# A change to a kernel

A Trainium2 kernel in raw Bass. Each change is traced through the code before it is run; then its result is given, and at the end why.

## The inputs

From the reference program:

~~~python
D_MODEL = 1024
BATCH = 1
SEQ = 1024
DEPTH = 1
DEC_BATCH = 8
DEC_SEQ = 1
PAST_LEN = 2048
PAGE_SIZE = 128
H_A = 4
HD_A = 64
G_B = 4
CHUNK_B = 128
W_B = 256
H_C = 4
HD_C = 64
DILATED_PAIRS = ((128, 1), (512, 4), (2048, 16))
WINDOW_C = 2048
N_BUCKETS = 32
MAX_DIST = 2048
POOL_WINDOWS = (2, 4, 8, 16)
G_D = 4
C_D = 64
POOL_BUF = 15
N_BRANCH = 4
MIX_W = 256
Q_BLOCK = 128
D_IN = 3 * H_A * HD_A + H_A + 2 * W_B + 3 * H_C * HD_C + G_D * C_D
N_EXPERTS = 16
N_GROUPS = 4
TOP_K = 2
D_EXPERT = 256
ALPHA = (2 * DEPTH) ** 0.25
BETA = (8 * DEPTH) ** -0.25
LN_EPS = 1e-5
NEG_INF = -1e30
kernel_name = 'hybrid_fox_gmlp_dilated_pool_moe_step'
~~~

The reference program's inputs, by name, type and shape:

~~~text
x_prompt: float32 [1, 1024, 1024]
x_sample: float32 [8, 1, 1024]
cache_k_a: float32 [1, 160, 128, 4, 64]
cache_v_a: float32 [1, 160, 128, 4, 64]
cache_logf_a: float32 [1, 160, 128, 4]
state_k_c: float32 [1, 8, 2048, 4, 64]
state_v_c: float32 [1, 8, 2048, 4, 64]
state_pool_d: float32 [1, 8, 15, 256]
page_table: int32 [8, 16]
w_in: float32 [1, 1024, 2308]
b_forget: float32 [1, 4]
sgu_ln_g: float32 [1, 256]
sgu_ln_b: float32 [1, 256]
w_spatial: float32 [1, 4, 128, 128]
b_spatial: float32 [1, 4, 128]
t5_table: float32 [32, 4]
w_pool: float32 [1, 4, 64, 64]
pool_scale: float32 [1, 256]
w_gate: float32 [1, 1024, 4096]
b_gate: float32 [1, 4, 1024]
w_branch: float32 [1, 4, 256, 1024]
w_out: float32 [1, 1024, 1024]
ln1_g: float32 [1, 1024]
ln1_b: float32 [1, 1024]
w_router: float32 [1024, 16]
b_router: float32 [16]
w1: float32 [1, 16, 1024, 256]
w3: float32 [1, 16, 1024, 256]
w2: float32 [1, 16, 256, 1024]
ln2_g: float32 [1, 1024]
ln2_b: float32 [1, 1024]
~~~

## The kernel

This version passes the check below. Parts that the changes do not touch are left out, as marked.

~~~python
import math
from contextlib import ExitStack
import numpy as np
import concourse.bass as bass
from concourse import mybir
F32 = mybir.dt.float32
F32R = mybir.dt.float32r
I32 = mybir.dt.int32
U32 = mybir.dt.uint32
ALU = mybir.AluOpType
ACT = mybir.ActivationFunctionType
AX = mybir.AxisListType
P = 128
D = 1024
KD = D // P
SEQ = 1024
NT = SEQ // P
NB = 8
TOK = SEQ + NB
# ... lines 20 to 24 left out
W = 256
# ... lines 26 to 37 left out
TBW = SEQ + P
WM = D + W
# ... lines 40 to 49 left out
def build(nc, a):
    ctx = ExitStack()
    with ctx:
        names = [0]
        BASE = 16512
        def at(off, shape, dt=F32):
            names[0] += 1
            return ctx.enter_context(placed(nc, f"b{names[0]}_{off}", shape, dt, BASE + off))
        sems = {}
# ... lines 59 to 65 stand in the diff
        }
        def S(name):
            name = GOES_ON.get(name, (name, 0))[0]
            if name not in sems:
                sems[name] = ctx.enter_context(nc.semaphore(name))
            return sems[name]
        def N(name, count):
            return GOES_ON[name][1] + count
        TOKB = KD * TOK * 4
        XT, OT, MT, RING = 0, TOKB, 2 * TOKB, 3 * TOKB
        RINGB = TOKB + 8192
        QK = RING + RINGB
        VR = QK + 16384
# ... lines 79 to 82 left out
        oT = at(OT, [P, 4, 2, TOK])
        mT = at(MT, [P, KD, TOK])
        w_ring = at(RING, [P, 2, KD, 512])
        p_T = at(RING + TOKB, [P, 2, SEQ])
        uv = at(QK, [P, NT + 1, 512])
        qT = at(QK, [P, 2, SEQ])
        kT = at(QK + 8192, [P, 2, SEQ])
# ... lines 90 to 104 left out
        p_sb = at(o, [P, 2, SEQ]); PSB = o; o += 8192
# ... lines 106 to 124 left out
        assert BASE + o <= 229368, BASE + o
        o = MT
# ... lines 127 to 135 left out
        kc = at(RING + TOKB, [P, 2, 3, W])
# ... lines 137 to 152 left out
        assert o <= RING, (o, RING)
        kq = [at(OT + (2 + u) * (TOKB // 4), [P, 8, W]) for u in range(2)]
        oh_rev = at(OT, [NBUCK + 1, TBW])
        tb_src = at(OT + 4608, [P, 4, TBW])
        oh_dec = at(OT + 23040, [NBUCK + 1, 4, P])
        t5 = at(OT + 25088, [NBUCK + 1, H])
        bands = at(PSB, [P, 4, 3, P])
        wpb = at(PSB + 6144, [P, 2, P])
        dT = at(RING, [P, 2, TOK])
        sd = at(PSB + 7168, [P, W])
        spool = at(RING + 16384, [P, 16, W])
        ps = ctx.enter_context(nc.psum_tensor("ps", [P, 8, 512], F32))
# ... lines 165 to 171 left out
        used = [0, 0]
        for br in range(2):
            for qt, _h in items:
                PT_USES[br].append(tuple(used))
                used[0] += 1
                used[1] += qt >= 4
                used[0] += _h == 1 and qt > 0
            used[0] += 1
            OUT_DONE.append(used[0])
# ... lines 181 to 192 left out
        oH, oL = at(QK, [P, 4, 2, TOK], F32R), at(OT, [P, 4, 2, TOK], F32R)
        wg, wL = at(BI + 4608, [P, 2, WM + 1]), at(BI + 4608, [P, 2, WM + 1], F32R)
        wH = [at(RING + TOKB, [P, WM], F32R), at(PSB, [P, WM], F32R)]
        assert BI + 4608 + 8 * (WM + 1) <= TMP and 8 * WM // 2 + 512 <= 8192
# ... lines 197 to 200 left out
        DX = D + 4
        wo_raw = [at(OT, [P, KD, 512]), at(XT, [P, KD, 512])]
        wo_lo = [at(OT, [P, KD, 512], F32R), at(XT, [P, KD, 512], F32R)]
        wo_hi = [at(QK, [P, KD, 512], F32R), at(XT + 16384, [P, KD, 512], F32R)]
        mL = at(MT, [P, KD, TOK], F32R)
        mring = at(QK + 16384, [P, 3, KD, P], F32R)
        ln1 = [at(TMP, [P, D]), at(NAT, [P, D])]
        wr = at(PSB + 4 * WM, [P, KD, NE])
        acc = at(RING, [P, NT + 1, DX])
        xin = at(OT + 16384, [P, 2, D])
        x1T = at(OT + 24576, [P, KD, P])
        cmp = at(OT + 28672, [P, 20, 4, 4])
        cmp16 = at(OT + 28672, [P, OVER, NE])
        FREE = QK + 28672
        w13_raw = [at(o, [P, 4, 512]) for o in (FREE, FREE + 8192, XT, QK + 8192)]
# ... lines 216 to 228 stand in the diff
        ln2 = at(FREE, [P, 2, D])
        junk = at(OT, [P, D])
        zeros = at(PSB + 4 * WM + 512, [P, DX // 2])
        CLEARED = 16 * 2 * (SLOTS // (2 * P))
        assert SLOTS // (2 * P) == 4 * (KD // 2) and 4 * WM + 512 + 2 * DX <= 8192
        rt = {}
        o = TMP + 4096
        for nm, shape, dt in (("before", [P, P], F32), ("ones2", [P, P], F32), ("valid", [P, 9], F32), ("tileno", [P, OVER], F32),
                              ("brow", [P, 16], F32), ("first", [P, 16], F32), ("base", [P, 16], F32), ("token", [P, 9], F32)):
# ... lines 238 to 240 left out
        assert o <= TMP + SW * 4
        o = PSB
# ... lines 243 to 245 left out
        assert o <= PSB + 4 * WM
        o = PSB + 4 * WM + 512
        for nm in ("near", "far", "tmp", "tmp2"):
            rt[nm] = at(o, [P, 9, 16])
            o += 576
        assert o <= PSB + 8192
        o = RING + (NT + 1) * DX * 4
# ... lines 253 to 257 left out
            rt[nm] = at(o, shape, dt)
            o += 4 * int(np.prod(shape[1:]))
            o += -o % 32
        st12 = at(o, [P, 2, 6]); o += 64
        mv2 = at(o, [P, 2]); o += 32
# ... lines 263 to 268 stand in the diff
        for j in range(NE - 8):
            QUEUE += [NE + over_order[j], j + 8]
        QUEUE += [NE + j for j in over_order[NE - 8:]]
        NQ = len(QUEUE)
        assert sorted(QUEUE) == list(range(NE + OVER))
        def emit_sp2(sp):
            def merge_weights(first, last):
                with sp.Fori(first // 2, last // 2) as i:
                    for u in range(2):
                        w0 = sp.snap(i * 2 + (1 + u), min_val=1, max_val=4 * KD)
                        src = a["w_merge"][bass.ds(i * 2 + u, 1)].rearrange("a p n -> (a p) n")
                        sp.wait_ge(S("merge_free"), w0)
                        sp.dma_start(wg[:, u, :], src).then_inc(S(f"wg{u}"), 16)
# ... lines 282 to 286 left out
            sp.dma_start(ln1[0][:], a["ln1_g"].to_broadcast([P, D])).then_inc(S("wo"), 16)
            sp.dma_start(ln1[1][:], a["ln1_b"].to_broadcast([P, D])).then_inc(S("wo"), 16)
            merge_weights(26, 32)
            for nm in ("before", "valid", "tileno", "first", "base", "token"):
# ... lines 291 to 299 left out
            for k in range(2):
                sp.dma_start(wo_raw[1][:, 4 * k:4 * k + 4, :], a["w_out"][:, 4 * k:4 * k + 4, 512:D]).then_inc(S(f"wo1_{k}"), 16)
            xs = a["xs"].rearrange("(t p) c -> t p c", p=P)
            used = {}
            def slots_of(q):
                if QUEUE[q] < NE:
                    return xs[QUEUE[q]]
                t = sp.snap(used[q] * QUEUE[q], min_val=0, max_val=NE + OVER - 1)
                return xs[bass.ds(t, 1)].rearrange("o p c -> (o p) c")
            def expert(q):
                if QUEUE[q] < NE:
                    return a["w13"][QUEUE[q]], a["w2"][QUEUE[q]]
                j = QUEUE[q] - NE
                e = sp.value_load(rt["tei"][0:1, j:j + 1], min_val=0, max_val=NE - 1)
                return (a["w13"][bass.ds(e, 1)].rearrange("a p n -> (a p) n"),
                        a["w2"][bass.ds(e, 1)].rearrange("a p n -> (a p) n"))
            def load_w13(m, src):
                half = m % 2
                sp.dma_start(w13_raw[m % 4][:].rearrange("p k n -> p (k n)"), src[:, half * 2048:(half + 1) * 2048],
                             cond=used.get(m // 2)).then_inc(S(f"w13_{m % 4}"), 16)
            def load_w2(q, src):
                sp.dma_start(w2[q % 3][:].rearrange("p k n -> p (k n)"), src, cond=used.get(q)).then_inc(S(f"w2_{q % 3}"), 16)
            def load_rows(q):
                if q >= 2:
                    sp.wait_ge(S("xl"), N("xl", 2 * (q - 1)))
                if QUEUE[q] >= NE:
                    j = QUEUE[q] - NE
                    used[q] = sp.value_load(rt["tei"][0:1, OVER + j:OVER + j + 1], min_val=0, max_val=1)
                    sp.wait_ge(S("scat_far"), 16 * 2 * (NT + 1))
                sp.dma_start(xg[:, q % 2, :], slots_of(q), cond=used.get(q)).then_inc(S(f"xg{q % 2}"), 16)
            def store_x1(s):
# ... lines 331 to 333 left out
                sp.dma_start(a["yd"][t * P:t * P + r, :], acc[0:r, s, 0:D]).then_inc(S("xd"), 16)
# ... lines 335 to 339 left out
                load_x(s)
                if s >= 3:
                    store_x1(s - 3)
            sp.wait_ge(S("y1"), NT + 1)
            load_w13(2, a["w13"][1])
            load_w13(3, a["w13"][1])
            sp.wait_ge(S("z"), NT + 1)
            load_w2(0, a["w2"][0])
            load_w2(2, a["w2"][2])
            for s in range(NT - 2, NT + 1):
                store_x1(s)
            sp.wait_ge(S("mask"), len(BATCHES))
            sp.wait_ge(S("lg"), NT + 1)
            sp.wait_ge(S("scat"), 16 * 2 * (NT + 1))
            load_rows(0)
            load_rows(1)
            sp.wait_ge(S("w13l"), N("w13l", 1))
            load_w13(4, a["w13"][2])
            sp.wait_ge(S("routed"), 1)
            load_w2(1, a["w2"][1])
            load_rows(2)
            sp.wait_ge(S("w13l"), N("w13l", 2))
            load_w13(5, a["w13"][2])
            for q in range(NQ):
                if q + 3 < NQ:
                    load_rows(q + 3)
                    src13, src2 = expert(q + 3)
                    for m in (2 * q + 6, 2 * q + 7):
                        sp.wait_ge(S("w13l"), N("w13l", m - 3))
                        load_w13(m, src13)
                if q + 3 < NQ:
                    sp.wait_ge(S("down"), N("down", q + 1))
                    load_w2(q + 3, src2)
            sp.wait_ge(S("w13l"), N("w13l", 2 * NQ))
            sp.wait_ge(S("hid"), N("hid", 2 * NQ))
            sp.dma_start(ln2[:, 0, :], a["ln2_g"].to_broadcast([P, D])).then_inc(S("ln2"), 16)
            sp.dma_start(ln2[:, 1, :], a["ln2_b"].to_broadcast([P, D])).then_inc(S("ln2"), 16)
            for u in range(2):
                sp.wait_ge(S(f"ys{u}"), 16 * (NQ // 2))
            for s in range(NT + 1):
                t = WORDER[s]
                r = rows(t)
                sp.dma_start(acc[0:r, s, 0:D], a["yd"][t * P:t * P + r, :]).then_inc(S(f"yg{s}"), 16)
            for s in range(NT + 1):
# ... lines 384 to 386 left out
                sp.dma_start(dst, acc[0:rows(t), s, 0:D]).then_inc(S("out"), 16)
# ... lines 388 to 393 left out
        def emit_pe2(pe, mm, tr):
            def mm3(out, hi, lo, mhi, mlo, start, stop):
                mm(out, hi, mhi, start=start, stop=False)
                mm(out, hi, mlo, start=False, stop=False)
                return mm(out, lo, mhi, start=False, stop=stop)
            for n in range(4):
                if n:
                    pe.wait_ge(S("os"), N("os", n))
                with pe.Fori(0, KD // 2) as i:
                    for u in range(2):
                        pe.wait_ge(S("wsplit"), i * 4 + (16 * n + 2 * u + 2))
                        hi, lo = wH[u], wL[:, u, :]
                        for c in range(3):
                            s = ((u + c) % 2) * 2
                            tk = slice(c * CH, (c + 1) * CH)
                            pe.wait_ge(S("mp"), i * 6 + (24 * n + 3 * u + c + 1))
                            for k in range(KD):
                                w = slice(k * P, (k + 1) * P)
                                m = mm3(ps[:, s, 0:CH], hi[:, w], lo[:, w], xH[:, k, tk], xL[:, k, tk], k == 0, k == KD - 1)
# ... lines 413 to 415 left out
                            for f in range(2):
                                w = slice(D + f * P, D + (f + 1) * P)
                                m = mm3(ps[:, s + 1, 0:CH], hi[:, w], lo[:, w], oH[:, n, f, tk], oL[:, n, f, tk], f == 0, f == 1)
                            m.then_inc(S("mb"), 1)
            def y_half(s, n):
# ... lines 421 to 424 left out
                pe.wait_ge(S("mlo"), s + 1)
                if n == 0:
                    pe.wait_ge(S("wo0s"), 8)
                for k in range(KD):
                    if n == 1 and s == 0:
                        pe.wait_ge(S("wo1s"), k + 1)
                    m = mm3(ps[0:r, (s % 2) * 2 + n, :], mring[:, s % 3, k, 0:r], mL[:, k, t * P:t * P + r],
# ... lines 432 to 446 left out
            def logits(s):
                r = rows(WORDER[s])
                pe.wait_ge(S("x1T"), s + 1)
                for k in range(KD):
                    m = mm(ps[0:r, 6 + batch_of(s) % 2, s * NE:(s + 1) * NE], x1T[:, k, 0:r], wr[:, k, :],
                           start=(k == 0), stop=(k == KD - 1))
                m.then_inc(S("lg"), 1)
            def positions(b):
# ... lines 455 to 458 left out
                mm(ps[:, 6 + b % 2, 256:256 + w], rt["before"][:], m_, start=True, stop=True)
                mm(ps[:, 6 + b % 2, 384:384 + w], rt["ones2"][:], m_, start=True, stop=True).then_inc(S("pos"), 1)
# ... lines 461 to 487 left out
            def hidden(q):
# ... lines 489 to 491 left out
                for half in range(2):
# ... lines 493 to 495 left out
                    for k in range(4):
                        m = mm3(ps[:, u, :], xT_hi[u][:, 4 * half + k, :], xT_lo[u][:, 4 * half + k, :],
                                w13_hi[j][:, k, :], w13_lo[j][:, k, :], half + k == 0, half == 1 and k == 3)
                    m.then_inc(S("hid"), 1)
# ... lines 500 to 519 stand in the diff
            hidden(0)
            h_transposes(0)
            for q in range(NQ):
                if q + 1 < NQ:
                    hidden(q + 1)
                if q + 2 < NQ:
                    x_transposes(q + 2)
                down(q)
                if q + 1 < NQ:
                    h_transposes(q + 1)
        def emit_act2(act):
            act.wait_ge(S("zeroed"), 1)
            xs0 = a["xs"].rearrange("(g n p) (c d) -> g c p n d", p=P, n=2, c=2)
            z0 = zeros[:].rearrange("p (o d) -> p o d", o=1).to_broadcast([P, 2, DX // 2])
            for n in range(4):
                with act.Fori(0, KD // 2) as i:
                    for c in range(2):
                        act.dma_start(xs0[bass.ds(i + 4 * n, 1), c].rearrange("g p n d -> (g p) n d"), z0).then_inc(S("xs0"), 16)
                    for j in range(6):
# ... lines 539 to 541 left out
                        act.activation(sg[:, j % 2, :], ps[:, (j % 2) * 2, 0:CH], ACT.Sigmoid, bias=bias
                                       ).then_inc(S("sgd"), 1)
            def merged_high(s):
# ... lines 545 to 548 left out
                act.copy(mring[:, s % 3, :, 0:r], mT[:, :, t * P:t * P + r]).then_inc(S("mhi"), 1)
# ... lines 550 to 552 left out
            for k in range(KD):
                act.wait_ge(S(f"wo1_{k // 4}"), 16)
                act.copy(wo_hi[1][:, k, :], wo_raw[1][:, k, :]).then_inc(S("wo1h"), 1)
            merged_high(2)
            def evict_x1T(s):
# ... lines 558 to 561 left out
                act.copy(x1T[:, :, 0:r], ps[:, 4:6, :].rearrange("p a b -> p (a b)").rearrange("p (k r) -> p k r", r=P)[:, :, 0:r]
# ... lines 563 to 587 left out
            def w13_high(m):
# ... lines 589 to 591 left out
                act.copy(w13_hi[m % 3][:].rearrange("p k n -> p (k n)"), w13_raw[m % 4][:].rearrange("p k n -> p (k n)")
                         ).then_inc(S("w13h"), 1)
            def rows_high(q):
# ... lines 595 to 597 left out
                for half in range(2):
                    act.wait_ge(S("xtr"), N("xtr", 2 * q + half + 1))
                    act.copy(xT_hi[u][:, 4 * half:4 * half + 4, :].rearrange("p k r -> p (k r)"), ps[:, 4 + half, :]
                             ).then_inc(S("xh"), 1)
            def silu(q):
                act.wait_ge(S("hid"), N("hid", 2 * (q + 1)))
                if q >= 2:
                    act.wait_ge(S("h"), N("h", q - 1))
                act.activation(hs[:, q % 2, :], ps[:, q % 2, 0:FE], ACT.Silu).then_inc(S("hs"), 1)
            def h_evict(q):
# ... lines 608 to 614 stand in the diff
                act.wait_ge(S("xl"), N("xl", 2 * (q + 1)))
# ... lines 616 to 626 stand in the diff
            for q in range(NQ):
                if q + 2 < NQ:
                    w13_high(2 * q + 4)
                if q + 1 < NQ:
                    silu(q + 1)
                if q + 2 < NQ:
                    rows_high(q + 2)
                    w13_high(2 * q + 5)
# ... lines 635 to 640 stand in the diff
                f = fs[0:r, s % 4]
                if s >= 4:
                    act.wait_ge(S("y_ready"), s - 3)
                act.wait_ge(S(f"yg{s}"), 16)
                act.activation(junk[0:r, :], z, ACT.Identity, accum_out=f[:, 0:1]).then_inc(S("sums"), 1)
                act.wait_ge(S("sums"), 3 * s + 1)
                act.activation(f[:, 1:2], f[:, 0:1], ACT.Copy, scale=-1.0 / D).then_inc(S("sums"), 1)
# ... lines 648 to 650 left out
                act.activation(f[:, 3:4], f[:, 2:3], ACT.Sqrt, scale=1.0 / D, bias=epsb[0:r, :]).then_inc(S("sd"), 1)
        def emit_dve2(dve, link):
            dve.sem_inc(S("mp"), 2)
            def split_weights(g, wait, high_done):
                dve.wait_ge(S(f"wg{g}"), wait)
                dve.tensor_copy(wH[g][:], wg[:, g, 0:WM]).then_inc(S("wsplit"), 1)
                dve.wait_ge(S("wsplit"), high_done)
                dve.tensor_tensor(wL[:, g, 0:WM], wg[:, g, 0:WM], wH[g][:].bitcast(F32), ALU.subtract
                                  ).then_inc(S("wsplit"), 1)
            def split_out_weights(k, done):
                raw, hi, lo = (w[:, bass.ds(k, 1), :].rearrange("p a n -> p (a n)") for w in (wo_raw[0], wo_hi[0], wo_lo[0]))
                dve.wait_ge(S("wo0"), 32)
                dve.tensor_copy(hi, raw).then_inc(S("wo0h"), 1)
                dve.wait_ge(S("wo0h"), done)
                dve.tensor_tensor(lo, raw, hi.bitcast(F32), ALU.subtract).then_inc(S("wo0s"), 1)
            def merge_weight(i, n, u, last):
                ch = i * 2 + u
                for c in range(3):
                    dst = mT[:, bass.ds(ch, 1), c * CH:(c + 1) * CH].rearrange("p a n -> p (a n)")
                    dve.wait_ge(S("sgd"), i * 6 + (24 * n + 3 * u + c + 1))
# ... lines 671 to 686 left out
            link(dve.tensor_tensor(oL[:, 0], oT[:, 0], oH[:, 0].bitcast(F32), ALU.subtract))
# ... lines 688 to 700 left out
            def merged_low(s):
# ... lines 702 to 705 left out
                dve.tensor_tensor(mL[:, :, t * P:t * P + r], m, mring[:, s % 3, :, 0:r].bitcast(F32), ALU.subtract).then_inc(S("mlo"), 1)
# ... lines 707 to 712 left out
            dve.tensor_copy(acc[:, :, D + 3], rt["token"][:])
# ... lines 714 to 716 left out
            for k in range(KD):
                dve.wait_ge(S("wo1h"), k + 1)
                dve.tensor_tensor(wo_lo[1][:, k, :], wo_raw[1][:, k, :], wo_hi[1][:, k, :].bitcast(F32), ALU.subtract
# ... lines 720 to 722 left out
            def normed(s):
# ... lines 724 to 726 left out
                z = acc[0:r, s, 0:D]
# ... lines 728 to 738 left out
                link(dve.scalar_tensor_tensor(z, z, mv2[0:r, 0:1], ln1[0][0:r, :], ALU.subtract, ALU.mult))
# ... lines 740 to 757 left out
            def choose(b):
                s0, s1 = BATCHES[b]
                n, sl = s1 - s0, slice(s0, s1)
# ... lines 761 to 783 left out
                link(dve.tensor_tensor(R["oh1"][:, sl], R["chosen"][:, sl], R["oh0"][:, sl], ALU.subtract))
# ... lines 785 to 790 left out
                link(dve.tensor_tensor(R["gsum"][:, sl], R["gsum"][:, sl], R["g0"][:, sl], ALU.subtract))
                link(dve.tensor_tensor(R["g0"][:, sl], R["g0"][:, sl], R["gsum"][:, sl], ALU.subtract))
                dve.tensor_tensor(acc[:, sl, D], R["g0"][:, sl], R["grec"][:, sl], ALU.mult)
                dve.tensor_tensor(acc[:, sl, D + 1], R["gsum"][:, sl], R["grec"][:, sl], ALU.mult)
                link(dve.tensor_copy(acc[:, sl, D + 2], R["top"][:, sl]))
            def place(b):
                s0, s1 = BATCHES[b]
                n, sl = s1 - s0, slice(s0, s1)
# ... lines 799 to 809 left out
            def pick(v, to, sl):
                dve.tensor_tensor(R["far"][:, sl], R["oh0"][:, sl], v[:, sl], ALU.mult)
                link(dve.tensor_tensor(R["tmp2"][:, sl], R["oh1"][:, sl], v[:, sl], ALU.mult))
                dve.tensor_reduce(R["slotf"][:, 0, sl], R["far"][:, sl], AX.X, ALU.add)
# ... lines 814 to 834 left out
            def far_slots():
                inc = R["inc"][:, 0, :]
                link(dve.tensor_tensor(R["so"][:], inc, R["nt"][:], ALU.subtract))
                link(dve.tensor_scalar(R["so"][:], R["so"][:], float(P), float(NE * P - P), ALU.mult, ALU.add))
                link(dve.tensor_tensor(R["tmp"][:], R["rank"][:], per_expert(R["so"][:], NT + 1), ALU.add))
                link(dve.tensor_tensor(R["tmp"][:], R["tmp"][:], R["near"][:], ALU.subtract))
# ... lines 841 to 844 left out
                pick(R["tmp"], R["slotO"], slice(0, NT + 1))
                dve.sem_inc(S("far"), 1)
# ... lines 847 to 858 left out
            def w13_low(m):
                dve.wait_ge(S("w13h"), N("w13h", m + 1))
                raw, lo, hi = (w[:].rearrange("p k n -> p (k n)") for w in (w13_raw[m % 4], w13_lo[m % 3], w13_hi[m % 3]))
                dve.tensor_tensor(lo, raw, hi.bitcast(F32), ALU.subtract).then_inc(S("w13l"), 1)
            def rows_low(q):
                u = q % 2
                dve.wait_ge(S(f"xg{u}"), 16 * (q // 2 + 1))
                mine = gt[:, q % 4]
                e = QUEUE[q]
                first = float(NE - e) if e < NE else rt["first_e"][:, e - NE:e - NE + 1]
                dve.tensor_scalar(rt["to"][:, q % 8:q % 8 + 1], xg[:, u, D + 3:D + 4], 0.0 if e < NE else rt["unused"][:, e - NE:e - NE + 1],
                                  4096.0, ALU.add, ALU.add)
                link(dve.tensor_scalar(mine[:, 0:1], xg[:, u, D + 2:D + 3], first, None, ALU.is_equal))
                dve.scalar_tensor_tensor(mine[:, 1:2], xg[:, u, D:D + 1], mine[:, 0:1], xg[:, u, D + 1:D + 2], ALU.mult, ALU.add)
                for half in range(2):
                    dve.wait_ge(S("xh"), N("xh", 2 * q + half + 1))
                    dve.tensor_tensor(xT_lo[u][:, 4 * half:4 * half + 4, :].rearrange("p k r -> p (k r)"),
                                      ps[:, 4 + half, :],
                                      xT_hi[u][:, 4 * half:4 * half + 4, :].bitcast(F32).rearrange("p k r -> p (k r)"), ALU.subtract).then_inc(S("xl"), 1)
            def times(q):
                u = q % 2
                dve.wait_ge(S("hs"), N("hs", q + 1))
# ... lines 881 to 898 stand in the diff
                if q + 2 < NQ:
                    w13_low(2 * q + 4)
                if q + 1 < NQ:
                    times(q + 1)
# ... lines 903 to 911 stand in the diff
                f = fs[0:r, s % 4]
                dve.wait_ge(S("sd"), NT + 1 + s + 2)
                link(dve.reciprocal(f[:, 4:5], f[:, 3:4]))
                dve.wait_ge(S("ln2"), 32)
                link(dve.scalar_tensor_tensor(z, z, f[:, 1:2], ln2[0:r, 0, :], ALU.add, ALU.mult))
# ... lines 917 to 919 left out
        def emit_pool2(pool):
# ... lines 921 to 931 left out
            def add_rows(q):
                u = q % 2
                if q:
                    pool.wait_ge(S(f"ys{1 - u}"), 16 * ((q - 1) // 2 + 1))
                pool.wait_ge(S("ya"), N("ya", q + 1))
                pool.wait_ge(S("yb"), N("yb", q + 1))
                pool.indirect_dma_start(a["yd"], bass.IndirectOffsetOnAxis(rt["to"][:, q % 8:q % 8 + 1], 0), yo[:, u, :], None,
                                        bounds_check=TOK - 1, oob_is_err=False, compute_op=ALU.add).then_inc(S(f"ys{u}"), 16)
            pool.wait_ge(S("far"), 1)
# ... lines 941 to 947 left out
            for q in range(3, NQ):
# ... lines 949 to 951 left out
        def _(sp):
# ... lines 953 to 986 left out
            sp.wait_ge(S("tb_src"), 12)
            sp.dma_start(a["tb_dram"].rearrange("h (p u) -> p h u", p=P), tb_src[:]).then_inc(S("tb_out"), 16)
# ... lines 989 to 993 left out
            def sample_out(chunk, pieces):
# ... lines 995 to 997 left out
                for out, lo in pieces:
                    sp.dma_start(a[out], s_nat[0:NB, lo:lo + W]).then_inc(S("out"), 16)
# ... lines 1000 to 1025 left out
            for g in range(4):
                lo = 64 * (g % 2)
                sp.dma_start(wpb[lo:lo + 64, g // 2, lo:lo + 64], a["w_pool"][g]).then_inc(S("bands"), 16)
            sp.wait_ge(S("sc_free"), 32)
            for h in range(H):
                src = a["tb_dram"][h, P - 1:P - 1 + P * (TBW - 1)].rearrange("(p u) -> p u", u=TBW - 1)[:, 0:SEQ]
                sp.dma_start(tb[:, h, :], src).then_inc(S("tb_in"), 16)
# ... lines 1033 to 1044 left out
        def _(pe):
            mm = nc.tensor.matmul
            def tr(out, in_, n=P):
                return nc.tensor.transpose(out, in_, ident[0:n, 0:n])
            def project(chunk, t):
# ... lines 1050 to 1058 left out
                for k in range(KD):
                    if t == NT:
                        for g in range(4):
                            c = slice(g * cw // 4, (g + 1) * cw // 4)
                            m = mm(ps[32 * g:32 * g + NB, j % 2, 0:cw // 4], xT[:, k, SEQ:TOK], w_ring[:, n % 2, k, c],
                                   start=(k == 0), stop=(k == KD - 1))
                    else:
                        m = mm(ps[:, j % 2, 0:cw], xT[:, k, t * P:(t + 1) * P], w_ring[:, n % 2, k, 0:cw],
# ... lines 1067 to 1072 left out
            for h in range(H):
                for q in range(3):
                    n = h * 3 + q
                    if n >= 2:
                        pe.wait_ge(S("tb_src"), n - 1)
                    mm(ps[:, 6 + n % 2, 0:384], t5[:, h:h + 1].to_broadcast([NBUCK + 1, P]), oh_rev[:, q * 384:(q + 1) * 384],
                       start=True, stop=True).then_inc(S("tb_mm"), 1)
            pe.wait_ge(S("tb_src"), 12)
            for i in range(4):
                m = mm(ps[:, 6, i * H:(i + 1) * H], oh_dec[:, i, :], t5[:], start=True, stop=True)
            m.then_inc(S("tb_mm"), 1)
# ... lines 1084 to 1087 left out
            for g in range(4):
                if g >= 2:
                    pe.wait_ge(S("ob"), g - 1)
                elif g == 0:
                    pe.wait_ge(S("tb_src"), 13)
                mm(ps[:, 6 + g % 2, :].rearrange("p (t c) -> p t c", t=NT), wsp[:, g, :],
                   uv[:, 0:NT, W + 64 * g:W + 64 * g + 64], start=True, stop=True).then_inc(S("band_mm"), 1)
            pe.wait_ge(S("ob"), 5)
            for t in range(NT + 1):
                if t >= 2:
                    pe.wait_ge(S("obT"), t - 1)
# ... lines 1099 to 1102 left out
            def qk_transposes(chunk, t, base):
# ... lines 1104 to 1107 left out
                elif chunk == "qka":
                    pe.wait_ge(S("obT"), NT + 1)
# ... lines 1110 to 1126 left out
            for h in range(H):
                for half in range(2):
                    if n >= 2:
                        pe.wait_ge(S("fb"), n - 1)
                    elif n == 0:
                        pe.wait_ge(S("ob"), 5)
                    for q in range(4):
                        t = half * 4 + q
                        o_ = ps[:, 6 + n % 2, q * P:(q + 1) * P]
                        mm(o_, lf[:, t, h:h + 1].to_broadcast([P, P]), tri_neg[:], start=True, stop=(t == 0))
                        if t:
                            m = mm(o_, lpre[:, t, h:h + 1].to_broadcast([P, P]), ones_neg[:], start=False, stop=True)
                    m.then_inc(S("fb_mm"), 1)
                    n += 1
            def attention(br, bias_ready, v_of, side):
                def scores(n):
                    qt, h = items[n]
                    L = P * (qt + 1)
                    if n >= 2:
                        pe.wait_ge(S("sc_free"), 32 * br + n - 1)
                    for c in range(0, L, 512):
                        e = min(L, c + 512)
                        last = e == L and br == 0
                        m = mm(ps[:, 2 * (n % 2) + c // 512, 0:e - c], q_of(br, h)[:, h // 2, qt * P:(qt + 1) * P],
                               kT[:, h // 2, c:e], start=True, stop=not last)
                        if last:
                            m = mm(ps[:, 2 * (n % 2) + c // 512, e - c - P:e - c], ident[:], causal[:],
# ... lines 1154 to 1163 left out
                def values(n):
# ... lines 1165 to 1168 left out
                    for c in range(1 + (qt >= 4)):
                        pe.wait_ge(S(f"pt_free{c}"), PT_USES[br][n][c] + 1)
                        for k in range(4 * c, min(qt + 1, 4 * c + 4)):
                            m = mm(ps[:, 6 + n % 2, 0:64], p_T[:, n % 2, k * P:(k + 1) * P], v_of(k, h),
# ... lines 1173 to 1199 left out
            def spread(br):
                pe.wait_ge(S("dmc"), br + 1)
                mm(ps[:, 6, P:P + 32], mcol[0:32, 0:1].to_broadcast([32, P]), ident[0:32, 0:32],
                   start=True, stop=True).then_inc(S("dmb"), 1)
            def total(br):
                pe.wait_ge(S("dsum"), br + 1)
                mm(ps[:, 6, 2 * P:2 * P + 32], ones[:], dsum[:], start=True, stop=True).then_inc(S("dtot"), 1)
            def values_a(s):
# ... lines 1208 to 1213 left out
                for r in range(nr):
                    a_, g = half * 8 + r, r % 4
                    w = (b * 17 + a_) * H
                    m = mm(ps[32 * g:32 * g + 32, 2 + b % 2, 0:W], pA[:, w:w + 32], kv[:, half, r, :],
                           start=(a_ < 4), stop=(a_ >= 13))
                m.then_inc(S("dv"), 1)
            def values_of_c(b, n):
# ... lines 1221 to 1224 left out
                for r in range(4):
                    w = (b * 4 + r) * H
                    m = mm(ps[32 * r:32 * r + 32, 6 + n % 2, P:P + W], pC[:, w:w + 32], values_c(b)[:, r, :], start=True, stop=True)
                m.then_inc(S("dv"), 1)
            def heads_out(br, bank):
                pe.wait_ge(S("vo"), N("vo", NB * (br + 1)))
                for b in range(NB):
                    for f in range(2):
                        m = mm(ps[:, bank, 384 + 2 * (NB * f + b):386 + 2 * (NB * f + b)], vo[:, b, f * P:(f + 1) * P], sel[:, 2 * f:2 * f + 2],
# ... lines 1234 to 1245 left out
            mm(ps[:, 6, 0:32], trisA[:], ltot[:], start=True, stop=True).then_inc(S("lsuf"), 1)
# ... lines 1247 to 1259 left out
            for g in range(4):
                if g >= 2:
                    pe.wait_ge(S("dn"), g - 1)
                col = slice(W + 64 * g, W + 64 * g + 64)
                pg = ps[:, g % 2, :].rearrange("p (t c) -> p t c", t=NT)
                mm(pg[:, 1:NT, :], bands[:, g, 1, :], vp[:, 1:NT, col], start=True, stop=False)
                mm(pg[:, 1:NT, :], bands[:, g, 2, :], vp[:, 0:NT - 1, col], start=False, stop=True)
                mm(pg[:, 0, :], bands[:, g, 0, :], vp[:, 0, col], start=True, stop=True).then_inc(S("band_mm"), 1)
            heads_out(0, 6)
            pe.wait_ge(S("dn"), 5)
            for t in range(NT + 1):
                if t >= 2:
                    pe.wait_ge(S("dT"), t - 1)
# ... lines 1273 to 1275 left out
                src = vp[:, t, W:2 * W] if t < NT else sd[0:NB, :]
# ... lines 1277 to 1279 left out
            pe.wait_ge(S("dT"), NT + 1)
# ... lines 1281 to 1301 left out
        def _(act):
            def evict(chunk, t):
# ... lines 1304 to 1306 left out
                src = ps[0:r, j % 2, :]
                if t == NT:
# ... lines 1309 to 1312 left out
                    for g in range(4):
                        src = ps[32 * g:32 * g + NB, j % 2, 0:q]
# ... lines 1315 to 1320 left out
                if chunk == "uv":
                    act.activation(uv[0:r, t, :], src, ACT.Gelu_apprx_tanh).then_inc(S("evicted"), 1)
                    return
                i = TILE_ORDER.index(t)
                if chunk in ("qka", "qkc"):
# ... lines 1326 to 1330 left out
                    act.copy(nat[:, t % 2, :], src).then_inc(S("evicted"), 1)
                elif chunk == "vfa":
                    if i == 1:
                        act.wait_ge(S("obT"), NT + 1)
                        act.wait_ge(S("out_vb"), 16)
                    act.copy(va[:, t, :], src[:, 0:W])
                    act.copy(fa[:, t, :], src[:, W:W + H]).then_inc(S("evicted"), 1)
                else:
# ... lines 1339 to 1341 left out
                    act.copy(vp[:, t, :], src).then_inc(S("evicted"), 1)
# ... lines 1343 to 1346 left out
            for n in range(12):
                h, q = n // 3, n % 3
                act.wait_ge(S("tb_mm"), n + 1)
                act.copy(tb_src[:, h, q * 384:(q + 1) * 384], ps[:, 6 + n % 2, 0:384]).then_inc(S("tb_src"), 1)
            act.wait_ge(S("tb_mm"), 13)
            act.copy(bC[:].rearrange("p s h -> p (s h)"), ps[:, 6, 0:16]).then_inc(S("tb_src"), 1)
# ... lines 1353 to 1357 left out
            act.activation(fae[:], faz[:], ACT.Exp, scale=-1.0).then_inc(S("softplus"), 1)
# ... lines 1359 to 1362 left out
            def values_out(b):
                act.wait_ge(S("dv"), 2 * b + 2)
                act.copy(vo[:, b, :], ps[:, 2 + b % 2, 0:W]).then_inc(S("vo"), 1)
            def attention(br):
                def weights(n):
                    qt, h = items[n]
                    L = P * (qt + 1)
# ... lines 1370 to 1373 left out
                def blocks(n):
# ... lines 1375 to 1379 left out
                    act.copy(p_T[:, n % 2, 0:w], ps[:, 4, 0:w]).then_inc(S("pt_free0"), 1)
# ... lines 1381 to 1410 left out
            for n in range(6):
                f, c = n // 3, n % 3
                act.wait_ge(S("po_mm"), n + 1)
                act.activation(oT[:, 3, f, c * CH:(c + 1) * CH], ps[:, n % 2, 0:CH], ACT.Copy,
                               scale=psc[:, f:f + 1]).then_inc(S("oDn"), 1)
# ... lines 1416 to 1420 left out
        def _(dve):
# ... lines 1422 to 1511 left out
            def qk_evict(chunk, first=1, last=8):
                br = ("qka", "qkc").index(chunk)
                for i in range(first, last + 1):
# ... lines 1515 to 1519 left out
                    src = ps[:, 4 + t % 2, :].rearrange("p (f r) -> p f r", f=4)
# ... lines 1521 to 1545 left out
            def decode_out(br, bank):
                dve.wait_ge(S("heads"), N("heads", br + 1))
                for f in range(2):
                    for hh in range(2):
                        src = ps[64 * hh:64 * hh + 64, bank, 384 + 16 * f:400 + 16 * f].rearrange("p (b h) -> p b h", h=2)[:, :, hh]
# ... lines 1551 to 1553 left out
            def attention(br, bias_of, side):
                def shifted(n):
                    qt, h = items[n]
                    L = P * (qt + 1)
                    dve.wait_ge(S("sc"), 32 * br + n + 1)
                    src = ps[:, 2 * (n % 2):2 * (n % 2) + 2, :].rearrange("p a b -> p (a b)")[:, 0:L]
# ... lines 1560 to 1618 left out
            def decode_softmax(br, s, before_total, between):
# ... lines 1620 to 1628 left out
                dve.tensor_tensor(s[:], s[:], mb, ALU.subtract).then_inc(S("dsh"), 1)
# ... lines 1630 to 1672 left out
        def _(pool):
            def gather(dst, src, index, sem):
                return pool.indirect_dma_start(dst, None, src, bass.IndirectOffsetOnAxis(index, 0)).then_inc(S(sem), 16)
# ... lines 1676 to 1752 left out
            for n in range(1, 4):
                pool.tensor_copy(oH[:, n], oT[:, n]).then_inc(S("oh"), 1)
                pool.wait_ge(S("oh"), N("oh", n))
                pool.tensor_tensor(oL[:, n], oT[:, n], oH[:, n].bitcast(F32), ALU.subtract).then_inc(S("os"), 1)
# ... lines 1757 to 1850 left out
~~~

## The check

Each version is built for the chip and then run in the instruction-level simulator with its race detector on. The run must end, and the outputs must be finite and agree with the reference within bounds. A version can fail by a data race, a semaphore race, a deadlock, NaN or inf, wrong values, a read of memory that it has not written, or a refusal by the build. The simulator fills memory that was never written with NaN and refuses most reads of bytes that still belong to an earlier tile.

## Change 1, to the kernel above

~~~diff
--- before.py
+++ after.py
@@ -59,7 +59,7 @@
         GOES_ON = {
             "hid": ("sc", 64), "h": ("sc_free", 64), "hs": ("ex", 64), "htr": ("pv", 64), "hT": ("evicted", 45),
             "xtr": ("proj", 45), "xh": ("pt0", 64), "xl": ("ks", 24), "w13h": ("kq", 24), "w13l": ("dv", 24),
-            "dna": ("tb_mm", 13), "down": ("tb_src", 13), "ya": ("obT", 9), "yb": ("dT", 9),
+            "w2h": ("sgd", 96), "w2l": ("wsplit", 64), "hl": ("mlo", 9), "dna": ("tb_mm", 13), "down": ("tb_src", 13), "ya": ("obT", 9), "yb": ("dT", 9),
             "kc0": ("kdma0", 128), "kc1": ("kdma1", 128), "self": ("wsp_m", 4), "selfs": ("tbl", 48), "selfd0": ("ident", 16), "selfd1": ("cst", 352),
             "vc0": ("vdma0", 128), "vc1": ("lfg", 128), "vc2": ("vdma1", 256),
             "vc3": ("qd0", 128), "os": ("softplus", 2), "oh": ("faz", 1), "vo": ("lpre", 1), "heads": ("ltot", 1),
@@ -216,13 +216,14 @@
         w13_hi = [at(XT + 8192 * (1 + j), [P, 4, 512], F32R) for j in range(3)]
         w13_lo = [at(o, [P, 4, 512], F32R) for o in (OT, OT + 8192, QK)]
         w2 = [at(o, [P, 2, D]) for o in (OT + 16384, OT + 24576, MT)]
+        w2_lo = [at(o, [P, 2, D], F32R) for o in (OT + 16384, OT + 24576, MT)]
+        w2_hi = [at(o, [P, 2, D], F32R) for o in (MT + 16384 + 8 * DX, PSB)]
         xg = at(MT + 8192, [P, 2, DX])
         yo = at(MT + 8192 + 8 * DX, [P, 2, D])
-        assert 8192 + 8 * DX + 8192 <= TOKB
+        assert 8192 + 8 * DX + 16384 <= TOKB
         xT_hi = [at(QK + 16384, [P, KD, P], F32R), at(QK + 20480, [P, KD, P], F32R)]
         xT_lo = [at(TMP, [P, KD, P], F32R), at(NAT, [P, KD, P], F32R)]
-        hT = at(QK + 24576, [P, 2, 2, P])
-        gt = at(QK + 26624, [P, 4, 2])
+        hT_hi, hT_lo = at(QK + 24576, [P, 2, 2, P], F32R), at(QK + 26624, [P, 2, 2, P], F32R)
         hs = at(FREE + 16384, [P, 2, FE])
         hn = at(FREE + 18432, [P, 2, FE])
         assert FREE + 20480 <= TMP
@@ -263,6 +264,7 @@
         rv = at(o, [P, 2]); o += 32
         epsb = at(o, [P, 1]); o += 32
         fs = at(o, [P, 4, 8]); o += 128
+        gt = at(o, [P, 4, 2]); o += 32
         assert o <= RING + RINGB
         over_order = [j // 2 if j % 2 == 0 else OVER - 1 - j // 2 for j in range(OVER)]
         QUEUE = list(range(8))
@@ -500,20 +502,22 @@
             def h_transposes(q):
                 pe.wait_ge(S("h"), N("h", q + 1))
                 if q >= 2:
-                    pe.wait_ge(S("hT"), N("hT", q - 1))
+                    pe.wait_ge(S("hl"), N("hl", q - 1))
                 for f in range(2):
                     m = tr(ps[:, 6 + q % 2, f * P:(f + 1) * P], hn[:, q % 2, f * P:(f + 1) * P])
                 m.then_inc(S("htr"), 1)
             def down(q):
                 u = q % 2
-                pe.wait_ge(S("hT"), N("hT", q + 1))
-                pe.wait_ge(S(f"w2_{q % 3}"), 16 * (q // 3 + 1))
+                pe.wait_ge(S("hl"), N("hl", q + 1))
+                pe.wait_ge(S("w2l"), N("w2l", q + 1))
                 for c in range(2):
                     if q >= 1:
                         name = "ya" if c == 0 else "yb"
                         pe.wait_ge(S(name), N(name, q))
                     for f in range(2):
-                        m = mm(ps[:, 2 + c, :], hT[:, u, f, :], w2[q % 3][:, f, c * 512:(c + 1) * 512], start=(f == 0), stop=(f == 1))
+                        cs = slice(c * 512, (c + 1) * 512)
+                        m = mm3(ps[:, 2 + c, :], hT_hi[:, u, f, :], hT_lo[:, u, f, :], w2_hi[u][:, f, cs], w2_lo[q % 3][:, f, cs],
+                                f == 0, f == 1)
                     m.then_inc(S("dna" if c == 0 else "down"), 1)
             x_transposes(0)
             x_transposes(1)
@@ -608,7 +612,7 @@
                 act.wait_ge(S("htr"), N("htr", q + 1))
                 if q >= 2:
                     act.wait_ge(S("down"), N("down", q - 1))
-                act.copy(hT[:, q % 2].rearrange("p f r -> p (f r)"), ps[:, 6 + q % 2, 0:2 * P]).then_inc(S("hT"), 1)
+                act.copy(hT_hi[:, q % 2].rearrange("p f r -> p (f r)"), ps[:, 6 + q % 2, 0:2 * P]).then_inc(S("hT"), 1)
             def out_low(q):
                 u = q % 2
                 act.wait_ge(S("dna"), N("dna", q + 1))
@@ -616,11 +620,22 @@
                 if q >= 2:
                     act.wait_ge(S(f"ys{u}"), 16 * (q // 2))
                 act.activation(yo[:, u, 0:512], ps[:, 2, :], ACT.Copy, scale=gt[:, q % 4, 1:2]).then_inc(S("ya"), 1)
+                act.wait_ge(S("down"), N("down", q + 1))
+                act.activation(yo[:, u, 512:D], ps[:, 3, :], ACT.Copy, scale=gt[:, q % 4, 1:2]).then_inc(S("yb"), 1)
+            def w2_high(q):
+                act.wait_ge(S(f"w2_{q % 3}"), 16 * (q // 3 + 1))
+                if q == 1:
+                    act.wait_ge(S("far"), 1)
+                elif q >= 2:
+                    act.wait_ge(S("down"), N("down", q - 1))
+                act.copy(w2_hi[q % 2][:].rearrange("p k n -> p (k n)"), w2[q % 3][:].rearrange("p k n -> p (k n)")
+                         ).then_inc(S("w2h"), 1)
             w13_high(0)
             w13_high(1)
             w13_high(2)
             rows_high(0)
             rows_high(1)
+            w2_high(0)
             silu(0)
             h_evict(0)
             w13_high(3)
@@ -635,6 +650,7 @@
                 out_low(q)
                 if q + 1 < NQ:
                     h_evict(q + 1)
+                    w2_high(q + 1)
             for s in range(NT + 1):
                 r = rows(WORDER[s])
                 z = acc[0:r, s, 0:D]
@@ -881,18 +897,23 @@
                 if q >= 2:
                     dve.wait_ge(S("htr"), N("htr", q - 1))
                 dve.tensor_tensor(hn[:, u, :], hs[:, u, :], ps[:, u, FE:2 * FE], ALU.mult).then_inc(S("h"), 1)
-            def out_high(q):
+            def w2_low(q):
+                dve.wait_ge(S("w2h"), N("w2h", q + 1))
+                raw, lo, hi = (w[:].rearrange("p k n -> p (k n)") for w in (w2[q % 3], w2_lo[q % 3], w2_hi[q % 2]))
+                dve.tensor_tensor(lo, raw, hi.bitcast(F32), ALU.subtract).then_inc(S("w2l"), 1)
+            def h_low(q):
                 u = q % 2
-                dve.wait_ge(S("down"), N("down", q + 1))
-                if q >= 2:
-                    dve.wait_ge(S(f"ys{u}"), 16 * (q // 2))
-                dve.tensor_scalar(yo[:, u, 512:D], ps[:, 3, :], gt[:, q % 4, 1:2], None, ALU.mult).then_inc(S("yb"), 1)
+                dve.wait_ge(S("hT"), N("hT", q + 1))
+                dve.tensor_tensor(hT_lo[:, u].rearrange("p f r -> p (f r)"), ps[:, 6 + u, 0:2 * P],
+                                  hT_hi[:, u].bitcast(F32).rearrange("p f r -> p (f r)"), ALU.subtract).then_inc(S("hl"), 1)
             w13_low(0)
             w13_low(1)
             w13_low(2)
             rows_low(0)
             rows_low(1)
+            w2_low(0)
             times(0)
+            h_low(0)
             overflow()
             w13_low(3)
             for q in range(NQ):
@@ -903,9 +924,11 @@
                 if q + 2 < NQ:
                     rows_low(q + 2)
                     w13_low(2 * q + 5)
-                out_high(q)
                 if q == 0:
                     far_slots()
+                if q + 1 < NQ:
+                    h_low(q + 1)
+                    w2_low(q + 1)
             def finish(s):
                 r = rows(WORDER[s])
                 z = acc[0:r, s, 0:D]
~~~

### Trace

1. Hunks in order.
   - `GOES_ON` gains `w2h` on `sgd` from 96, `w2l` on `wsplit` from 64, and `hl` on `mlo` from 9.
   - Memory gains `w2_lo` (in place over `w2`), `w2_hi` at `MT + 16384 + 8*DX` and at `PSB`, and `hT_hi`/`hT_lo` at QK+24576/QK+26624. `gt` moves behind `fs`.
   - PE: `h_transposes` waits `hl`, and `down` waits `hl` and `w2l` and runs `mm3` into banks 2 and 3.
   - ACT: `h_evict` writes `hT_hi`, `out_low` takes both halves of `yo`, and `w2_high` is new.
   - DVE: `out_high` goes; `w2_low` and `h_low` come, the latter reading banks 6/7.

2. Do the continued semaphores start at the right counts? `sgd` is incremented once per j in `range(6)`, 4 trips of i, 4 of n: 96. The last old wait is 18+72+3+2+1 = 96. `wsplit` gets 2 per split over 4·4·2 = 32 splits: 64, and PE's largest wait is 12+48+2+2 = 64. `mlo` gets one per `merged_low`, nine tiles: 9, and PE waits at most `s + 1` = 9. Each continuation is incremented by the same engine as before (ACT, DVE, DVE). The old waits lie in phases whose results feed the expert rows, so no old wait can be met by a new increment.

3. `yb` continues `dT` at 9, now from ACT instead of DVE. Its count stays one per q, and both `down(q)` and `add_rows(q)` wait `N("yb", ...)` as counts. PE consumed the old `dT` waits long before `down(0)`, so the changed incrementer is ordered behind them.

4. Space in MT: TOKB = 8·1032·4 = 33024. With DX = 1028, `xg` covers 8192..16416, `yo` 16416..24608, `w2_hi[0]` 24608..32800. The assert has 8192+8224+16384 = 32800 ≤ 33024. `w2[2]` is 0..8192. No overlap.

5. Space in RING: `acc` takes 9·1028·4 = 37008 and RINGB is 41216, which leaves 4208 bytes for the small tables. `gt` needs 4·2·4 = 32. Part of that list is left out, so no total can be formed; the assert guards it. `gt` lies above `acc`, so the `yd` reload does not reach it.

6. `hT_hi` is 2·2·128·4 = 2048 bytes, ending at QK+26624; `hT_lo` ends at QK+28672 = FREE. Is `mring` (QK+16384..28672) still live? PE read it in `y_half`, and `h_low(0)` waits `hT`, which waits `htr`, from a later PE instruction. PE matmuls complete in program order, as the Trainium skill's TensorE page states, so those reads are over.

7. `w2_hi[0]` covers old `mL` bytes. Before `w2_high(0)`, ACT ran `rows_high(1)`, which waits `xtr` from transposes issued after every y matmul. DVE's writes there reached PE through `mlo`. This closes too.

8. `w2_hi[1]` at PSB covers dead `wH[1]`, `wr` (PSB+5120..5632), `zeros`, and the routing tables `near`, `far`, `tmp`, `tmp2` up to 7936. Could ACT overwrite these while DVE still uses them in `far_slots`? `w2_high(1)` has `act.wait_ge(S("far"), 1)`, raised after the last `pick` of `far_slots`. Logit reads of `wr` precede PE's expert work. `zeros` is already overlaid by `near`/`far` in the passing code, written earlier than `w2_high(1)`. Which names stand in PSB..PSB+5120 is left out; the printed lines show no later reader proven to be there.

9. Does that `far` wait make a cycle? DVE before `far_slots`: `w13_low(4)`, `times(1)`, `rows_low(2)`, `w13_low(5)`. These need ACT's `w13_high(4)`, `silu(1)`, `rows_high(2)`, `w13_high(5)`, all issued before `w2_high(1)`. `far` does not depend on `w2_high(1)`.

10. Startup. DVE: `rows_low(1)`, `w2_low(0)`, `times(0)`, `h_low(0)`, `overflow()`. `w2_low(0)` needs `w2_0`, which SP loads right after `z`, ahead of its `routed` wait. `h_low(0)` needs `h_evict(0)`, which needs PE `h_transposes(0)`, which needs `times(0)`. `hidden(0)` needs only chunks 0 and 1. Thus `overflow()` is reached without `w2_1`, whose load sits behind `routed`.

11. Loop, q=0: PE `hidden(1)` needs chunks 2 and 3, and `w13_high(3)`/`w13_low(3)` precede both loops. `down(0)` finds `hl` and `w2l` at one each. ACT `out_low(0)` drains it, PE transposes h(1), ACT `h_evict(1)`, DVE `h_low(1)`, `w2_low(1)`. Middle, q=5: `down(5)` needs `hl` 6 and `w2l` 6, both from iteration 4. `w2_high(6)` needs the load issued after `down` count 4 and waits itself for count 5. All are behind PE. Last, q=NQ-1: only `down` and `out_low` run; the guards skip the rest.

12. In-place `w2_lo`: ACT reads raw, increments `w2h`; DVE waits `w2h` count q+1 and subtracts element over element with `tensor_tensor`, which has no two-port mode. The next load into slot q%3 waits `down` q+1. `w2_hi[q%2]` waits count q-1, hence down(q-2), its last reader. A conditional load that is skipped leaves finite low parts, and unused rows get an offset raised by 4096.

13. `hT_lo[u]`: `h_low(q)` follows `hT`, whose ACT copy followed `down` count q-1. Banks 6/7: ACT reads, then DVE after `hT`, then PE after `hl` q-1, so no two engines meet in one bank. Bank 3 is read by ACT after `down`, rewritten after `yb`.

14. Removed waits: DVE loses `down` and `ys`. Does `rows_low(q+2)` still spare `gt` and `to`? It follows `times(q+1)`, which needs `hs` from `silu(q+1)`, placed after `out_low(q-1)`. `gt[(q+2)%4]` was last read by `out_low(q-2)`. `to[(q+2)%8]` was last used by add q-6, and `out_low(q-1)` waited for add q-3. ACT's `ys{u}` wait stands before both `yo` halves.

15. Operands: all three `mm3` products pair F32R with F32R, output 512 fp32 in one bank; f=0 starts, f=1 stops. `h_low` has one PSUM and one SBUF input, writing SBUF. hi·hi + hi·lo + lo·hi is the split used for w13, so accuracy improves.

16. No fault follows. The riskiest access is `w2_hi[1]` over the PSB tables, closed by `act.wait_ge(S("far"), 1)` as far as the printed lines show; the hidden table placement and the RING assert are what remain. The forecast is that it passes.

Verdict before the run: it passes the check (chance of passing: 84 in 100).

### Result

The version read memory that it had not written, or went out of bounds.

~~~text
RuntimeError: Attempt to read data for sbuf tensor b113_57600_161 (id: 118) accessed memory that's potentially conflicting with
  - b116_57600_164 (line 1784, 
~~~

## Trying a fix

The message, cut after "line 1784, ", refuses a read of `b113_57600_161` because of `b116_57600_164`. Offset 57600 is 33024 + 24576, that is OT+24576; the three `w2` tiles directly precede the three `w2_lo` tiles, so 113 and 116 are `w2[1]` and `w2_lo[1]`. `w2_low` leaves the bytes to `w2_lo[1]`; only a new load returns them to `w2[1]`. `load_w2` has `cond=used.get(q)`, so an unused overflow tile skips it and `w2_high` reads the old low part, likely first at q=10, whose tile is OVER-1. Step 12 judged that skip harmless. The in-place `w2_lo` line set this off. A repair can rewrite `w2` before every split; loading unconditionally does so without new space. `w13_raw` and `xg` are not split in place, so their conditions may stay.

~~~diff
--- before.py
+++ after.py
@@ -321,5 +321,5 @@
                              cond=used.get(m // 2)).then_inc(S(f"w13_{m % 4}"), 16)
             def load_w2(q, src):
-                sp.dma_start(w2[q % 3][:].rearrange("p k n -> p (k n)"), src, cond=used.get(q)).then_inc(S(f"w2_{q % 3}"), 16)
+                sp.dma_start(w2[q % 3][:].rearrange("p k n -> p (k n)"), src).then_inc(S(f"w2_{q % 3}"), 16)
             def load_rows(q):
                 if q >= 2:
~~~

Every `w2_high(q)` now reads bytes that a load wrote after the slot's last `w2_low`. Counts, order and space stay the same, and the load still follows `down` of the slot's previous user. The new risk is the expert number of an unused tile: `value_load` declares it within 0..NE-1, but its computation is left out. Unused tiles keep their raised row offsets. A later fault hidden by this stop remains possible; passing is likely. Chance of passing: 83 in 100.

The patched version passed the check.

The patched version passed, which confirms that the skipped load was the fault; it was not run on a chip. The patch cures it, giving up the skip of `w2` loads for unused overflow tiles. The pass does not show which q failed first. "Unused tiles keep their raised row offsets" guesses at left-out lines: `4096.0` is added for every tile, and the value of `rt["unused"]` is not printed.

## Why change 1 failed

The deciding rule, from the stated check, is that most reads of bytes still belonging to an earlier tile are refused, whatever their value, the copy in `w2_high(q)` among them. Before the change no expert-loop instruction wrote a `w2` slot under another name, so a skipped load left readable old weights.

A chip would likely be unharmed (not run): the leftovers are finite, and the skipped tile's rows are meant to be dropped by `rt["unused"]` and `bounds_check=TOK - 1`.

The trace in hindsight. Step 12 went wrong. It said "A conditional load that is skipped leaves finite low parts" and closed on the values, without asking under which name the next read takes those bytes.

The printed code showed it: a condition in `load_w2`, none in `w2_high(q)`, and the same three offsets for `w2_lo` and `w2`. Running q=10 through `QUEUE` by hand would have exposed the risk; step 11 tried only the trips q=0, q=5 and the last. None of the tiles 0, 1, 5 and 6 that it touched is an overflow tile, and the last, which is one, was read only for `down` and `out_low`.

The offset raised by 4096 that step 12 names does not single out an unused overflow tile; what is meant to mark one is the added `rt["unused"]`. Step 15's "so accuracy improves" has no support: the product before the change was a plain F32 matmul, and the split leaves out lo·lo. Step 16's "No fault follows" was false, and its riskiest access, `w2_hi[1]` over the PSB tables, was not the one that failed; the patched version passed with that placement unchanged.

To carry over. When a change overwrites a loaded buffer in place under a second name, check that a write under the first name really runs before each later read under that name: a load skipped by its condition leaves the next unconditional read on the other tile's bytes, and the simulator refuses most such reads.
